# Last layer's feed-forward on the latent stream: normalised input built once, paired up-projections read from PSUM

A Trainium2 kernel in Tile, reviewed for correctness before it was run.

## The reference

~~~python
import math
import jax, jax.numpy as jnp
from jax import lax
import numpy as np
D_MODEL = 1024
BATCH = 1
SEQ = 256
DEPTH = 4
GRID_W = 64
CTX_LEN = 256
N_MIXERS = 3
CHUNK = 128
EPS = 1e-6
CM_WIDTH = 2 * D_MODEL
CM_GROUPS = 8
LRU_WIDTH = D_MODEL
LRU_HEADS = 4
LRU_BLOCK = LRU_WIDTH // LRU_HEADS
LRU_CONV = 4
LRU_PAD = (2, 1)
LRU_C = 8.0
MLSTM_HEADS = 4
MLSTM_QK = D_MODEL // 2
MLSTM_V = D_MODEL
MLSTM_DK = MLSTM_QK // MLSTM_HEADS
MLSTM_DV = MLSTM_V // MLSTM_HEADS
FFN_HIDDEN = (8 * D_MODEL // 3) // 128 * 128
FFN_CONV = 3
N_CM = (DEPTH + 2) // 3
N_LRU = (DEPTH + 1) // 3
N_ML = DEPTH // 3
kernel_name = "hybrid_chunkmlp_rglru_mlstm_prefix_dit"
def rms_norm(x, g):
    xf = x.astype(jnp.float32)
    y = xf * lax.rsqrt(jnp.mean(xf * xf, axis=-1, keepdims=True) + EPS)
    return (y * g.astype(jnp.float32)).astype(x.dtype)
def layer_norm(x, g, b):
    xf = x.astype(jnp.float32)
    mu = jnp.mean(xf, axis=-1, keepdims=True)
    var = jnp.mean(jnp.square(xf - mu), axis=-1, keepdims=True)
    y = (xf - mu) * lax.rsqrt(var + EPS)
    return (y * g.astype(jnp.float32) + b.astype(jnp.float32)).astype(x.dtype)
def modulate(h, shift, scale):
    return h * (1.0 + scale) + shift
def dwconv1d(x, w, pad):
    return lax.conv_general_dilated(x, w[:, None, :].astype(x.dtype), (1,), [pad],
                                    dimension_numbers=('NWC', 'WIO', 'NWC'),
                                    feature_group_count=x.shape[-1])
def dwconv2d(x, w):
    return lax.conv_general_dilated(x, w[:, :, None, :].astype(x.dtype), (1, 1), [(1, 1), (1, 1)],
                                    dimension_numbers=('NHWC', 'HWIO', 'NHWC'),
                                    feature_group_count=x.shape[-1])
def chunk_mlp(h, w_in, b_in, v_g, v_b, w_s, b_s, w_out):
    bsz, t, _ = h.shape
    z = jax.nn.gelu(h @ w_in + b_in)
    u, v = jnp.split(z, 2, axis=-1)
    v = layer_norm(v, v_g, v_b)
    v = v.reshape(bsz, t // CHUNK, CHUNK, CM_GROUPS, CM_WIDTH // CM_GROUPS)
    s = jnp.einsum('gpq,bnqgc->bnpgc', w_s, v) + jnp.transpose(b_s)[:, :, None]
    return (u * s.reshape(bsz, t, CM_WIDTH)) @ w_out
def _linear_combine(e1, e2):
    a1, b1 = e1
    a2, b2 = e2
    return a1 * a2, a2 * b1 + b2
def rglru_scan(xr, w_rg, b_rg, w_ig, b_ig, lam, h0):
    bsz, t, w = xr.shape
    xh = xr.reshape(bsz, t, LRU_HEADS, LRU_BLOCK)
    r = jax.nn.sigmoid(jnp.einsum('bthi,hij->bthj', xh, w_rg).reshape(bsz, t, w) + b_rg)
    i = jax.nn.sigmoid(jnp.einsum('bthi,hij->bthj', xh, w_ig).reshape(bsz, t, w) + b_ig)
    log_a = -LRU_C * r * jax.nn.softplus(-lam)
    a = jnp.exp(log_a)
    b = jnp.sqrt(-jnp.expm1(2.0 * log_a)) * (i * xr)
    b = b.at[:, 0].add(a[:, 0] * h0)
    _, hs = lax.associative_scan(_linear_combine, (a, b), axis=1)
    return hs, hs[:, -1]
def lru_mixer(hc, hl, w_in, conv_w, conv_b, w_rg, b_rg, w_ig, b_ig, lam, w_out, ctx_out):
    def branches(h):
        y, xr = jnp.split(h @ w_in, 2, axis=-1)
        xr = dwconv1d(xr, conv_w, LRU_PAD) + conv_b
        return jax.nn.gelu(y), xr.astype(jnp.float32)
    yc, xc = branches(hc)
    yl, xl = branches(hl)
    zero = jnp.zeros((hl.shape[0], LRU_WIDTH), jnp.float32)
    def direction(d, xc_d, xl_d):
        p = (w_rg[d], b_rg[d], w_ig[d], b_ig[d], lam[d])
        hc_d, s_ctx = rglru_scan(xc_d, *p, zero)
        hl_d, _ = rglru_scan(xl_d, *p, s_ctx)
        return hc_d, hl_d
    hcf, hlf = direction(0, xc, xl)
    hcb, hlb = direction(1, jnp.flip(xc, 1), jnp.flip(xl, 1))
    ol = ((hlf + jnp.flip(hlb, 1)).astype(hl.dtype) * yl) @ w_out
    oc = ((hcf + jnp.flip(hcb, 1)).astype(hc.dtype) * yc) @ w_out if ctx_out else None
    return oc, ol
def mlstm_chunked(q, k, v, ig, lf, state):
    bsz, nh, t, _ = q.shape
    dv = v.shape[-1]
    nc = t // CHUNK
    def to_chunks(a):
        return jnp.moveaxis(a.reshape(bsz, nh, nc, CHUNK, *a.shape[3:]), 2, 0)
    causal = jnp.tril(jnp.ones((CHUNK, CHUNK), bool))
    def step(carry, xs):
        C, n, m = carry
        qc, kc, vc, ic, fc = xs
        b = jnp.cumsum(fc, axis=-1)
        dlog = jnp.where(causal, b[..., :, None] - b[..., None, :] + ic[..., None, :], -jnp.inf)
        inter = b + m[..., None]
        m_t = jnp.maximum(inter, jnp.max(dlog, axis=-1))
        dw = jnp.exp(dlog - m_t[..., None])
        iw = jnp.exp(inter - m_t)
        s = jnp.einsum('bhtd,bhsd->bhts', qc, kc) * dw
        num = iw[..., None] * jnp.einsum('bhtd,bhde->bhte', qc, C) + jnp.einsum('bhts,bhse->bhte', s, vc)
        den = iw * jnp.einsum('bhtd,bhd->bht', qc, n) + jnp.sum(s, axis=-1)
        h = num / jnp.maximum(jnp.abs(den), jnp.exp(-m_t))[..., None]
        b_end = b[..., -1]
        wlog = b_end[..., None] - b + ic
        m_new = jnp.maximum(b_end + m, jnp.max(wlog, axis=-1))
        decay = jnp.exp(b_end + m - m_new)
        w = jnp.exp(wlog - m_new[..., None])
        C = decay[..., None, None] * C + jnp.einsum('bhs,bhsd,bhse->bhde', w, kc, vc)
        n = decay[..., None] * n + jnp.einsum('bhs,bhsd->bhd', w, kc)
        return (C, n, m_new), h
    state, hs = lax.scan(step, state, (to_chunks(q), to_chunks(k), to_chunks(v), to_chunks(ig), to_chunks(lf)))
    return jnp.moveaxis(hs, 0, 2).reshape(bsz, nh, t, dv), state
def mlstm_mixer(hc, hl, w_in, b_gate, norm_g, w_out, ctx_out):
    splits = [MLSTM_QK, 2 * MLSTM_QK, 2 * MLSTM_QK + MLSTM_V, 2 * MLSTM_QK + 2 * MLSTM_V]
    def project(h):
        bsz, t, _ = h.shape
        q, k, v, o, g = jnp.split(h @ w_in, splits, axis=-1)
        def heads(a, d):
            return jnp.transpose(a.reshape(bsz, t, MLSTM_HEADS, d), (0, 2, 1, 3)).astype(jnp.float32)
        g = g.reshape(bsz, t, 2, 2, MLSTM_HEADS).astype(jnp.float32) + b_gate.astype(jnp.float32)
        g = jnp.transpose(g, (2, 3, 0, 4, 1))
        return heads(q, MLSTM_DK) * MLSTM_DK ** -0.5, heads(k, MLSTM_DK), heads(v, MLSTM_DV), o, g
    qc, kc, vc, oc_g, gc = project(hc)
    ql, kl, vl, ol_g, gl = project(hl)
    bsz = hl.shape[0]
    zero = (jnp.zeros((bsz, MLSTM_HEADS, MLSTM_DK, MLSTM_DV), jnp.float32),
            jnp.zeros((bsz, MLSTM_HEADS, MLSTM_DK), jnp.float32),
            jnp.zeros((bsz, MLSTM_HEADS), jnp.float32))
    def run(d, rev):
        f = (lambda a: jnp.flip(a, axis=2)) if rev else (lambda a: a)
        hc_d, st = mlstm_chunked(f(qc), f(kc), f(vc), f(gc[d, 0]), f(jax.nn.log_sigmoid(gc[d, 1])), zero)
        hl_d, _ = mlstm_chunked(f(ql), f(kl), f(vl), f(gl[d, 0]), f(jax.nn.log_sigmoid(gl[d, 1])), st)
        return f(hc_d), f(hl_d)
    hcf, hlf = run(0, False)
    hcb, hlb = run(1, True)
    def readout(hf, hb, o, dtype):
        h = hf + hb
        h = h * lax.rsqrt(jnp.mean(h * h, axis=-1, keepdims=True) + EPS)
        b_, _, t, _ = h.shape
        h = (jnp.transpose(h, (0, 2, 1, 3)).reshape(b_, t, MLSTM_V) * norm_g).astype(dtype)
        return (jax.nn.sigmoid(o) * h) @ w_out
    ol = readout(hlf, hlb, ol_g, hl.dtype)
    oc = readout(hcf, hcb, oc_g, hc.dtype) if ctx_out else None
    return oc, ol
def conv_ffn(h, w_up, conv_w, conv_b, w_down, on_grid):
    bsz, t, _ = h.shape
    z = h @ w_up
    if on_grid:
        rows = t // GRID_W
        z = dwconv2d(z.reshape(bsz, rows, GRID_W, z.shape[-1]), conv_w).reshape(bsz, t, z.shape[-1])
    else:
        z = dwconv1d(z, conv_w[FFN_CONV // 2], (1, 1))
    g, u = jnp.split(z + conv_b, 2, axis=-1)
    return (jax.nn.silu(g) * u) @ w_down
def setup_inputs(seed: int = 0) -> dict:
    key = jax.random.key(seed)
    ks = iter(jax.random.split(key, 48))
    D = D_MODEL
    F = FFN_HIDDEN
    def nrm(shape, scale):
        return jax.random.normal(next(ks), shape, jnp.float32) * scale
    def gain(shape):
        return 1.0 + nrm(shape, 0.02)
    x = nrm((BATCH, SEQ, D), 1.0)
    c = nrm((BATCH, D), 1.0)
    ctx = nrm((BATCH, CTX_LEN, D), 1.0)
    c_ctx = nrm((D,), 1.0)
    norm1_g = gain((DEPTH, D))
    norm2_g = gain((DEPTH, D))
    mod_w = nrm((DEPTH, D, 6 * D), 0.5 * D ** -0.5)
    mod_b = nrm((DEPTH, 6 * D), 0.02)
    ffn_w_up = nrm((DEPTH, D, 2 * F), D ** -0.5)
    ffn_conv_w = nrm((DEPTH, FFN_CONV, FFN_CONV, 2 * F), 1.0 / FFN_CONV)
    ffn_conv_b = nrm((DEPTH, 2 * F), 0.02)
    ffn_w_down = nrm((DEPTH, F, D), F ** -0.5)
    cm_w_in = nrm((N_CM, D, 2 * CM_WIDTH), D ** -0.5)
    cm_b_in = nrm((N_CM, 2 * CM_WIDTH), 0.02)
    cm_v_g = gain((N_CM, CM_WIDTH))
    cm_v_b = nrm((N_CM, CM_WIDTH), 0.02)
    cm_w_s = nrm((N_CM, CM_GROUPS, CHUNK, CHUNK), CHUNK ** -0.5)
    cm_b_s = 1.0 + nrm((N_CM, CM_GROUPS, CHUNK), 0.02)
    cm_w_out = nrm((N_CM, CM_WIDTH, D), CM_WIDTH ** -0.5)
    lru_w_in = nrm((N_LRU, D, 2 * LRU_WIDTH), D ** -0.5)
    lru_conv_w = nrm((N_LRU, LRU_CONV, LRU_WIDTH), LRU_CONV ** -0.5)
    lru_conv_b = nrm((N_LRU, LRU_WIDTH), 0.02)
    lru_w_rg = nrm((N_LRU, 2, LRU_HEADS, LRU_BLOCK, LRU_BLOCK), LRU_BLOCK ** -0.5)
    lru_b_rg = nrm((N_LRU, 2, LRU_WIDTH), 0.02)
    lru_w_ig = nrm((N_LRU, 2, LRU_HEADS, LRU_BLOCK, LRU_BLOCK), LRU_BLOCK ** -0.5)
    lru_b_ig = nrm((N_LRU, 2, LRU_WIDTH), 0.02)
    p = jax.random.uniform(next(ks), (N_LRU, 2, LRU_WIDTH), jnp.float32, 0.9, 0.999)
    lru_lambda = jnp.log(p) - jnp.log1p(-p)
    lru_w_out = nrm((N_LRU, LRU_WIDTH, D), LRU_WIDTH ** -0.5)
    ml_w_in = nrm((N_ML, D, 2 * MLSTM_QK + 2 * MLSTM_V + 4 * MLSTM_HEADS), D ** -0.5)
    ig_b = nrm((N_ML, 2, 1, MLSTM_HEADS), 0.1)
    fg_b = jax.random.uniform(next(ks), (N_ML, 2, 1, MLSTM_HEADS), jnp.float32, 3.0, 6.0)
    ml_b_gate = jnp.concatenate([ig_b, fg_b], axis=2)
    ml_norm_g = gain((N_ML, MLSTM_V))
    ml_w_out = nrm((N_ML, MLSTM_V, D), MLSTM_V ** -0.5)
    final_norm_g = gain((D,))
    return {"x": x, "c": c, "ctx": ctx, "c_ctx": c_ctx,
            "norm1_g": norm1_g, "norm2_g": norm2_g, "mod_w": mod_w, "mod_b": mod_b,
            "ffn_w_up": ffn_w_up, "ffn_conv_w": ffn_conv_w, "ffn_conv_b": ffn_conv_b, "ffn_w_down": ffn_w_down,
            "cm_w_in": cm_w_in, "cm_b_in": cm_b_in, "cm_v_g": cm_v_g, "cm_v_b": cm_v_b,
            "cm_w_s": cm_w_s, "cm_b_s": cm_b_s, "cm_w_out": cm_w_out,
            "lru_w_in": lru_w_in, "lru_conv_w": lru_conv_w, "lru_conv_b": lru_conv_b,
            "lru_w_rg": lru_w_rg, "lru_b_rg": lru_b_rg, "lru_w_ig": lru_w_ig, "lru_b_ig": lru_b_ig,
            "lru_lambda": lru_lambda, "lru_w_out": lru_w_out,
            "ml_w_in": ml_w_in, "ml_b_gate": ml_b_gate, "ml_norm_g": ml_norm_g, "ml_w_out": ml_w_out,
            "final_norm_g": final_norm_g}
def reference(x, c, ctx, c_ctx, norm1_g, norm2_g, mod_w, mod_b,
              ffn_w_up, ffn_conv_w, ffn_conv_b, ffn_w_down,
              cm_w_in, cm_b_in, cm_v_g, cm_v_b, cm_w_s, cm_b_s, cm_w_out,
              lru_w_in, lru_conv_w, lru_conv_b, lru_w_rg, lru_b_rg, lru_w_ig, lru_b_ig,
              lru_lambda, lru_w_out,
              ml_w_in, ml_b_gate, ml_norm_g, ml_w_out, final_norm_g):
    xl = x
    xc = ctx
    cond_lat = jax.nn.silu(c)
    cond_ctx = jax.nn.silu(c_ctx)
    for l in range(DEPTH):
        kind = l % N_MIXERS
        j = l // N_MIXERS
        last = l == DEPTH - 1
        sh1, sc1, g1, sh2, sc2, g2 = jnp.split((cond_lat @ mod_w[l] + mod_b[l])[:, None, :], 6, axis=-1)
        csh1, csc1, cg1, csh2, csc2, cg2 = jnp.split(cond_ctx @ mod_w[l] + mod_b[l], 6, axis=-1)
        hl = modulate(rms_norm(xl, norm1_g[l]), sh1, sc1)
        if kind == 0:
            cm_args = (cm_w_in[j], cm_b_in[j], cm_v_g[j], cm_v_b[j], cm_w_s[j], cm_b_s[j], cm_w_out[j])
            ol = chunk_mlp(hl, *cm_args)
            oc = None if last else chunk_mlp(modulate(rms_norm(xc, norm1_g[l]), csh1, csc1), *cm_args)
        elif kind == 1:
            hc = modulate(rms_norm(xc, norm1_g[l]), csh1, csc1)
            oc, ol = lru_mixer(hc, hl, lru_w_in[j], lru_conv_w[j], lru_conv_b[j], lru_w_rg[j], lru_b_rg[j],
                               lru_w_ig[j], lru_b_ig[j], lru_lambda[j], lru_w_out[j], not last)
        else:
            hc = modulate(rms_norm(xc, norm1_g[l]), csh1, csc1)
            oc, ol = mlstm_mixer(hc, hl, ml_w_in[j], ml_b_gate[j], ml_norm_g[j], ml_w_out[j], not last)
        ffn_args = (ffn_w_up[l], ffn_conv_w[l], ffn_conv_b[l], ffn_w_down[l])
        xl = xl + g1 * ol
        xl = xl + g2 * conv_ffn(modulate(rms_norm(xl, norm2_g[l]), sh2, sc2), *ffn_args, True)
        if not last:
            xc = xc + cg1 * oc
            xc = xc + cg2 * conv_ffn(modulate(rms_norm(xc, norm2_g[l]), csh2, csc2), *ffn_args, False)
    return rms_norm(xl, final_norm_g)
_drawn_inputs = setup_inputs
def setup_inputs(seed=0):
    import zlib
    import numpy as np
    out = dict(_drawn_inputs(seed))
    spreads = {}
    factors = {'norm1_g': 3.482,
     'norm2_g': 5.463,
     'ffn_conv_b': 5.393,
     'cm_b_in': 5.057,
     'cm_v_g': 8.0,
     'cm_v_b': 8.0,
     'cm_b_s': 8.0,
     'lru_b_rg': 32.779,
     'lru_b_ig': 22.329,
     'ml_norm_g': 64.0,
     'final_norm_g': 8.041,
     'lru_conv_b': 4.725}
    for name, (base, spread) in spreads.items():
        noise = np.random.default_rng([zlib.crc32(name.encode()), seed]).standard_normal(out[name].shape)
        drawn = base * np.exp(spread * noise) if base else spread * noise
        out[name] = __import__('jax').numpy.asarray(drawn.astype(out[name].dtype))
    for name, factor in factors.items():
        out[name] = (out[name] * factor).astype(out[name].dtype)
    return out
~~~

## The kernel before

This version passed the check below.

Parts that the change does not touch are left out, as marked.

~~~python
import numpy as np
from contextlib import ExitStack
import concourse.bass as bass
import concourse.bacc as _bacc
import concourse.tile as _tile
from concourse import mybir
F32 = mybir.dt.float32
F32R = mybir.dt.float32r
BF16 = mybir.dt.bfloat16
I32 = mybir.dt.int32
AF = mybir.ActivationFunctionType
OP = mybir.AluOpType
PSUM = bass.MemoryType.PSUM
P = 128
D = 1024
KT = D // P
T = 256
DEPTH = 4
NM = 3
F = 2688
FT = F // P
CMW = 2048
EPS = 1e-6
RSQRT_SEED = 0x5F3759DF
PCOLS = {}
# ... lines 26 to 31 left out
NPC = _o
CTX, LAT = 0, 1
LRU_ORDER = "x0 x1 g0 x2 s0 y0 g1 x3 s1 y1 g2 p0 s2 y2 y3 p1 g3 s3 y4 y5 y6 y7 p2 p3".split()
STG = (2, 2, 2, 3, 2, 3)
MV = ((1, 0), (2, 4), (3, 5))
PR = (2, 1.7, 0, 2.2, 0, 4, 0, 2.2, 0, 2.7, 0, 0, 0)
KO = (2, 8, 3)
NHP = 700
HOLD = 3
LEAD = 2
# ... lines 42 to 44 left out
def _body(es, tc, nc, a):
    const = es.enter_context(tc.tile_pool(name="const", bufs=1))
    slot = es.enter_context(tc.tile_pool(name="slot", bufs=28))
    mwp = es.enter_context(tc.tile_pool(name="mwp", bufs=3))
    wraw = es.enter_context(tc.tile_pool(name="wraw", bufs=3))
    whip = es.enter_context(tc.tile_pool(name="whip", bufs=4))
    tmp = es.enter_context(tc.tile_pool(name="tmp", bufs=2))
    small = es.enter_context(tc.tile_pool(name="small", bufs=2))
    psp = es.enter_context(tc.tile_pool(name="psp", bufs=8, space=PSUM))
    V, S, G, PE, SP = nc.vector, nc.scalar, nc.gpsimd, nc.tensor, nc.sync
    def psum():
        return psp.tile([P, 512], F32, tag="ps", name="ps")
    def big(shape, dt=F32, name="T"):
        return slot.tile(shape, dt, tag="T", name=name)
    pc = const.tile([P, NPC], F32, name="pc")
    xs = [const.tile([P, 2 * T], F32, name=f"x{k}") for k in range(KT)]
    ident = const.tile([P, P], F32, name="ident")
    ones = const.tile([P, P], F32, name="ones")
    def diag():
        jp = big([P, P], F32, "jp")
        G.iota(jp, pattern=[[1, P]], base=0, channel_multiplier=-1, allow_small_or_imprecise_dtypes=True)
        return jp
    jp = diag()
    V.tensor_scalar(ident, jp, 0.0, None, op0=OP.is_equal)
    V.memset(ones, 1.0)
    ccp = const.tile([P, KT, 32], F32, name="ccp")
    V.memset(ccp, 0.0)
    sel8 = const.tile([P, 8], F32, name="sel8")
    V.tensor_copy(sel8.rearrange("p (v s b) -> p v s b", v=2, s=2),
                  ident.rearrange("p (v b x) -> p v b x", v=2, b=2)[:, :, :, 0:2].rearrange("p v b s -> p v s b"))
    def after(later, earlier):
        tc.add_manual_dep(later.ins, earlier.ins.name, mybir.DependencyInfo(
# ... lines 77 to 80 left out
    def col(name, i):
        o = PCOLS[name] + i
        return pc[:, o:o + 1]
    mt = {}
    def mod_load(grp, k):
        l, m, half, blk = grp
        raw = mwp.tile([P, D], F32, tag="mw", name="mw")
        src = a["mod_w"][l, m, half, k]
        if blk is None:
            SP.dma_start(raw, src)
        else:
            SP.dma_start(raw[:, :512].rearrange("p (v x) -> p v x", v=2),
                         src.rearrange("p (v b x) -> p v b x", v=2, b=2)[:, :, blk])
        return raw
    mps = [None]
    def mod_mul(raw, grp, k):
        w = 256 if grp[3] is None else 128
        if k == 0:
            mps[0] = psum()
        for q in range(4):
            PE.matmul(mps[0][32 * q:32 * q + 32, :w], ccp[:, k], raw[:, q * w:(q + 1) * w], start=k == 0,
# ... lines 102 to 104 left out
    def mod_columns(grp, ps, w):
        l, m, half, blk = grp
        rows = tmp.tile([P, 256], F32, tag="mrow", name="mrow", bufs=1)
# ... lines 108 to 110 left out
        for t in range(n):
            PE.matmul(tp.rearrange("p (c t) -> p c t", t=n)[:, :, t], rows[:, t * P:(t + 1) * P], sel8,
                      start=t == 0, stop=t == n - 1, skip_group_check=True)
        c = half * 4 + (0 if blk is None else blk * 2)
        for x, v in enumerate(MV[m]):
            if (l, v) not in mod:
                mod[l, v] = const.tile([P, 2, 8], F32, name=f"m{l}{v}")
                for s in range(2):
                    mt[l, s, v] = mod[l, v][:, s]
            f = mod[l, v][:, :, c:c + 2 * n]
            def cols(name, o):
                o += PCOLS[name] + c
                return pc[:, None, o:o + 2 * n].to_broadcast([P, 2, 2 * n])
            V.tensor_tensor(f, tp[:, x * 4 * n:(x + 1) * 4 * n].rearrange("p (s i) -> p s i", s=2),
                            cols("mb", l * 48 + v * 8), op=OP.add)
            if v in (1, 4):
                V.scalar_tensor_tensor(f, f, 1.0, cols("n1" if v == 1 else "n2", l * 8), op0=OP.add, op1=OP.mult)
            if half == 1 and blk != 0:
                ready.add((l, v))
    mod = {}
    jobs = [((l, m, half, None), k) for l in range(DEPTH) for m in range(3) for half in range(2)
            for k in range(KT) if l + m]
    done = [0]
    credit = [0.0]
    ready = set()
    fence, last_act = [None], [None]
    loaded = []
    def pump(n):
# ... lines 139 to 142 left out
    def mod_more():
        if done[0] < len(jobs):
            job = jobs[done[0]]
            loaded.append((mod_load(*job), job))
            done[0] += 1
    def mod_step():
        while len(loaded) < LEAD and done[0] < len(jobs):
            mod_more()
        if loaded:
            raw, job = loaded.pop(0)
            mod_mul(raw, *job)
        mod_more()
    def need(l, v):
        while (l, v) not in ready:
            mod_step()
    wcount = [0]
    lo_mix = [4]
    hi_v = [False]
    def wsplit(src, n):
        raw = wraw.tile([P, D], F32, tag="wr", name="wr")
        SP.dma_start(raw[:, :n], src)
        return split(raw, n)
    def split(raw, n):
        hi = whip.tile([P, D], F32R, tag="wh", name="wh")
        if hi_v[0]:
            V.tensor_copy(hi[:, :n], raw[:, :n])
        else:
            S.activation(hi[:, :n], raw[:, :n], AF.Copy)
        lo = whip.tile([P, D], F32R, tag="wl", name="wl")
        wcount[0] += 1
        e = V if wcount[0] % lo_mix[0] == 0 else G
        e.tensor_tensor(lo[:, :n], raw[:, :n], hi[:, :n].bitcast(F32), op=OP.subtract)
        return hi, lo
    def mm3(out, l2, r2, start, stop):
        (lh, ll), (rh, rl) = l2, r2
        PE.matmul(out, lh, rh, start=start, stop=False)
        PE.matmul(out, lh, rl, start=False, stop=False)
        PE.matmul(out, ll, rh, start=False, stop=stop)
    def pair(t, c0, c1):
        return t[:, 0, c0:c1], t[:, 1, c0:c1]
    def split_act(dst, src, e=G):
        if hi_v[0]:
            V.tensor_copy(dst[:, 0], src)
        else:
            S.activation(dst[:, 0], src, AF.Copy)
        e.tensor_tensor(dst[:, 1], src, dst[:, 0].bitcast(F32), op=OP.subtract)
    def project(src, nkt, rhs, W):
        out = psum()
        done_k = 0
        nch = -(-nkt * P // D)
        per = nkt // nch
        for c in range(nch):
            hi, lo = wsplit(src[:, c * per * P:(c + 1) * per * P], per * P)
            for k in range(per):
                kk = c * per + k
                sl = slice(k * P, (k + 1) * P)
                mm3(out[:, :W], (hi[:, sl], lo[:, sl]), pair(rhs[kk], 0, W), kk == 0, kk == nkt - 1)
        return out
    def project_by_stream(srcs, nkt, rhs, streams, each=None, k_outer=False):
        per = nkt // -(-nkt * P // D)
        outs = [psum() for _ in srcs]
        w = [[wsplit(src[:, c * P:(c + per) * P], per * P) for c in range(0, nkt, per)] for src in srcs]
        for i, s in enumerate(streams):
            order = [(n, kk) for n in range(len(outs)) for kk in range(nkt)]
            if k_outer:
                ko = KO[len(streams) - 1 + i]
                order.sort(key=lambda t: (min(t[1], ko), t[0], t[1]))
            for n, kk in order:
                hi, lo = w[n][kk // per]
                sl = slice(kk % per * P, kk % per * P + P)
                mm3(outs[n][:, i * T:i * T + T], (hi[:, sl], lo[:, sl]), pair(rhs[kk], i * T, i * T + T),
                    kk == 0, kk == nkt - 1)
                if each and kk == nkt - 1:
                    each(n, outs[n], s)
        return outs
    def rsqrt(dst, src, n, scale):
        v = small.tile([P, 8], F32, tag="rv", name="rv")
        ops = [V.tensor_scalar(v[:, :n], src, scale, EPS, op0=OP.mult, op1=OP.add)]
        y = small.tile([P, 8], F32, tag="ry", name="ry")
        t = small.tile([P, 8], F32, tag="rt", name="rt")
        ops.append(V.tensor_scalar(y[:, :n].bitcast(I32), v[:, :n].bitcast(I32), 1, None, op0=OP.logical_shift_right))
        ops.append(V.tensor_scalar(y[:, :n].bitcast(I32), y[:, :n].bitcast(I32), -1, RSQRT_SEED, op0=OP.mult, op1=OP.add))
        Y, X, A = y[:, :n], t[:, :n], v[:, :n]
        ops.append(V.tensor_tensor(X, Y, Y, op=OP.mult))
        ops.append(V.scalar_tensor_tensor(X, X, -1.0, A, op0=OP.mult, op1=OP.mult))
        ops.append(V.scalar_tensor_tensor(X, X, 10.0 / 3.0, X, op0=OP.add, op1=OP.mult))
        ops.append(V.scalar_tensor_tensor(Y, X, 5.0, Y, op0=OP.add, op1=OP.mult))
        ops.append(V.tensor_tensor(X, Y, Y, op=OP.mult))
        ops.append(V.scalar_tensor_tensor(X, X, -0.5 * 0.375 ** 3, A, op0=OP.mult, op1=OP.mult))
        ops.append(V.scalar_tensor_tensor(dst, X, 1.5 * 0.375, Y, op0=OP.add, op1=OP.mult))
        return ops
    ahead = [None]
    E2 = T + 2
    def start_ahead(l, which):
        va, vb = (1, 0) if which == 1 else (4, 3)
        need(l, va)
        need(l, vb)
        A, B = mt[l, LAT, va], mt[l, LAT, vb]
        hu = []
        for k in range(KT):
            t = big([P, 2, E2], F32R, "hu")
            b = B[:, k:k + 1].to_broadcast([P, 2])
            G.tensor_copy(t[:, 0, T:], b)
            G.tensor_tensor(t[:, 1, T:], b, t[:, 0, T:].bitcast(F32), op=OP.subtract)
            hu.append(t)
        ahead[0] = (A, hu)
    def fill_ahead(k):
        A, hu = ahead[0]
        xc, a1 = xs[k][:, T:], A[:, k:k + 1]
        S.activation(hu[k][:, 0, :T], xc, AF.Copy, scale=a1)
        V.scalar_tensor_tensor(hu[k][:, 1, :T], xc, a1, hu[k][:, 0, :T].bitcast(F32), op0=OP.mult, op1=OP.subtract)
    def project_ahead(srcs):
        _, hu = ahead[0]
        ahead[0] = None
        outs = [psum() for _ in srcs]
        w = [wsplit(src, D) for src in srcs]
        for kk, (n, (hi, lo)) in [(kk, t) for kk in range(KT) for t in enumerate(w)]:
            sl = slice(kk * P, kk * P + P)
            mm3(outs[n][:, :E2], (hi[:, sl], lo[:, sl]), pair(hu[kk], 0, E2), kk == 0, kk == KT - 1)
        return outs
    def finish_ahead(outs, rb, res, seq):
        rbs = big([P, T], F32, "rbs")
        S.activation(rbs, rb, AF.Copy)
        for z in outs:
            t = big([P, T + 1], F32, "zn")
            S.activation(t[:, T:], z[:, T:T + 1], AF.Copy)
            seq.append(V.tensor_tensor(t[:, :T], z[:, :T], rbs, op=OP.mult))
            res.append((t[:, :T], t[:, T:]))
    acc, parts = {}, {}
    alone = [False]
    def square(k, s):
        c = slice(s * T, s * T + T)
        n = 2 if alone[0] else 1
        if k < n:
            acc[s, k] = tmp.tile([P, T], F32, tag=f"acc{s - k}", name="acc", bufs=1)
            S.activation(acc[s, k], xs[k][:, c], AF.Square)
            parts[s] = [acc[s, k]] if k == 0 else parts[s] + [acc[s, k]]
            return
        q = tmp.tile([P, T], F32, tag="nt", name="sq", bufs=4)
        S.activation(q, xs[k][:, c], AF.Square)
        if k < KT - n:
            (V if alone[0] else G).tensor_tensor(acc[s, k % n], acc[s, k % n], q, op=OP.add)
        else:
            parts[s].append(q)
    def rstd(streams, seq):
        n = 2 * len(streams)
        rb = psum()
        p = rb[:, :4] if n == 4 else rb[:, T:T + 4]
        for i, s in enumerate(streams):
            for q in parts[s]:
                for t in range(2):
                    o = p[:, 2 * i + t:2 * i + t + 1]
                    PE.matmul(o, q[:, t * P:(t + 1) * P], ones[:, :1], start=i == t == 0 and q is parts[s][0],
                              stop=q is parts[s][-1], skip_group_check=True)
        r = small.tile([P, 4], F32, tag="rs", name="rs")
        seq.extend(rsqrt(r[:, :n], p[:, :n], n, 1.0 / D))
        for i in range(n):
            PE.matmul(rb[:, i * P:(i + 1) * P], r[:, i:i + 1].to_broadcast([P, P]), ident, start=True, stop=True)
        return {s: rb[:, i * T:i * T + T] for i, s in enumerate(streams)}
    def scale_shift(l, which, s, k, rb, dst, seq):
        va, vb = (1, 0) if which == 1 else (4, 3)
        A, B = mt[l, s, va], mt[l, s, vb]
        t = tmp.tile([P, T], F32, tag="nt", name="nt", bufs=4)
        seq.append(V.scalar_tensor_tensor(t, xs[k][:, s * T:s * T + T], A[:, k:k + 1], rb, op0=OP.mult, op1=OP.mult))
        last_act[0] = S.activation(dst[:, 0], t, AF.Identity, bias=B[:, k:k + 1])
        seq.append(V.scalar_tensor_tensor(dst[:, 1], t, B[:, k:k + 1], dst[:, 0].bitcast(F32),
                                          op0=OP.add, op1=OP.subtract))
    def normed(l, which, streams, h, mid=None):
        need(l, (1, 4)[which - 1])
        need(l, (0, 3)[which - 1])
        off = 0 if len(streams) == 1 else T
        seq = []
        with tc.high_priority(offset=NHP):
            for s in streams:
                rb = rstd([s], seq)[s]
                for k in range(KT):
                    scale_shift(l, which, s, k, rb, h[k][:, :, s * off:s * off + T], seq)
                    if k:
                        seq[-3:-1] = seq[-2:-4:-1]
        if mid:
            mid(rb, seq)
        in_order(seq)
        fence[0] = seq[-1]
    def new_h(streams):
        W = T * len(streams)
        return [big([P, 2, W], F32R, "h") for k in range(KT)]
    def residual(l, v, k, ps, streams, off=None):
        need(l, v)
        if off is None:
            off = 0 if len(streams) == 1 else T
        for s in streams:
            xc = xs[k][:, s * T:s * T + T]
            V.scalar_tensor_tensor(xc, ps[:, s * off:s * off + T], mt[l, s, v][:, k:k + 1], xc,
                                   op0=OP.mult, op1=OP.add)
            square(k, s)
            if ahead[0]:
                fill_ahead(k)
    def out_proj(l, v, srcs, ks, nkt, rhs, streams, tail, npump):
        W = T * len(streams)
        if len(streams) == 1:
            tail = 0
        m = len(ks) - tail
        for i in range(m):
            ps = project(srcs[i], nkt, rhs, W)
            residual(l, v, ks[i], ps, streams)
            pump(npump)
        if tail:
            project_by_stream(srcs[m:], nkt, rhs, streams,
                              lambda n, out, s: residual(l, v, ks[m + n], out, [s], T))
            pump(npump * tail)
    def ffn(l, streams, npump):
        W = T * len(streams)
        cv = tmp.tile([P, 420], F32, tag="cv", name="cv", bufs=1)
        SP.dma_start(cv, a["conv"][l])
        names = [(0, 0), (1, 0), (0, 1)][:STG[3] if len(streams) == 2 else 2]
        Z = {}
        late = ahead[0] is not None
        if late:
            h = ahead[0][1]
            zz = project_ahead([a["w_up"][l, u * FT + i] for u, i in names])
            seq = []
            with tc.high_priority(offset=NHP):
                rb = rstd(streams, seq)[LAT]
                rbs = big([P, T], F32, "rbs")
                S.activation(rbs, rb, AF.Copy)
            in_order(seq)
            fence[0] = seq[-1]
        else:
            h = new_h(streams)
            normed(l, 2, streams, h)
            zz = project_by_stream([a["w_up"][l, u * FT + i] for u, i in names], KT, h, streams, k_outer=True)
        for nm, z in zip(names, zz):
            Z[nm] = z
        def scaled(z):
            t = big([P, T + 1], F32, "zn")
            S.activation(t[:, T:], z[:, T:E2 - 1], AF.Copy)
            V.tensor_tensor(t[:, :T], z[:, :T], rbs, op=OP.mult)
            S.activation(t[:, :T], t[:, :T], AF.Identity, bias=t[:, T:])
            return t
        def conv(z, i):
            o = tmp.tile([P, W], F32, tag="cvo", name="cvo", bufs=4)
            def w(tap):
                return cv[:, tap * 42 + i:tap * 42 + i + 1]
            S.activation(o, z[:, :W], AF.Identity, bias=w(9), scale=w(4))
            if len(streams) == 2:
                V.scalar_tensor_tensor(o[:, 1:T], z[:, 0:T - 1], w(3), o[:, 1:T], op0=OP.mult, op1=OP.add)
                V.scalar_tensor_tensor(o[:, 0:T - 1], z[:, 1:T], w(5), o[:, 0:T - 1], op0=OP.mult, op1=OP.add)
            zl = z[:, W - T:W].rearrange("p (r c) -> p r c", r=4)
            ol = o[:, W - T:W].rearrange("p (r c) -> p r c", r=4)
            for tap in (0, 1, 2, 3, 5, 6, 7, 8):
                dr, dc = tap // 3 - 1, tap % 3 - 1
                r0, r1 = max(0, -dr), min(4, 4 - dr)
                c0, c1 = max(0, -dc), min(64, 64 - dc)
                od = ol[:, r0:r1, c0:c1]
                V.scalar_tensor_tensor(od, zl[:, r0 + dr:r1 + dr, c0 + dc:c1 + dc], w(tap), od,
                                       op0=OP.mult, op1=OP.add)
            return o
        n_on = 4 if len(streams) == 2 else 8
        per = 512 // W
        accs, hid = [], []
        def down(*ii):
            w = [wsplit(a["w_dn"][l, i, :, :n_on * P], n_on * P) for i in ii]
            for n, (i, (hi, lo)) in [(n, t) for n in range(n_on) for t in zip(ii, w)]:
                o = accs[n // per][:, (n % per) * W:(n % per) * W + W]
                sl = slice(n * P, n * P + P)
                rh, rl = pair(hid[i], 0, W)
                first = i == 0 and n % per == 0
                PE.matmul(o, hi[:, sl], rh, start=first, stop=False, skip_group_check=True)
                PE.matmul(o, hi[:, sl], rl, start=False, stop=False, skip_group_check=True)
                PE.matmul(o, lo[:, sl], rh, start=False, stop=i == FT - 1, skip_group_check=True)
        LAG = 2 if len(streams) == 2 else 5
        lo_mix[0] = 10 ** 6 if len(streams) == 2 else 8
        def up(u, i):
            z = Z[u, i] if (u, i) in Z else project(a["w_up"][l, u * FT + i], KT, h, E2 if late else W)
            return scaled(z) if late else z
        nxt = (up(0, 0), up(1, 0)) if late else None
        for i in range(FT):
            if late:
                (zg, zu), nxt = nxt, (up(0, i + 1), up(1, i + 1)) if i + 1 < FT else None
            else:
                zg = up(0, i)
                zu = up(1, i)
            g = conv(zg, i)
            u = conv(zu, FT + i)
            S.activation(g, g, AF.Silu)
            gu = V.tensor_tensor(g, g, u, op=OP.mult)
            if i <= HOLD:
                fence[0] = gu
            hd = big([P, 2, W], F32R, "hid")
            split_act(hd, g, V if len(streams) == 1 and i == FT - 1 else G)
            hid.append(hd)
            if i == LAG:
                accs.extend(psum() for _ in range(n_on // per))
            if i >= LAG:
                down(i - LAG)
            if i >= HOLD:
                pump(npump[0] * (HOLD + 1 if i == HOLD else 1))
        last = 2 if len(streams) == 2 else 2
        for i in range(FT - LAG, FT - last):
            down(i)
        if l == 2:
            start_ahead(3, 1)
        down(*range(FT - last, FT))
        lo_mix[0] = 2
        with tc.high_priority(offset=300):
            for n in range(n_on):
                residual(l, 5, n, accs[n // per][:, (n % per) * W:(n % per) * W + W], streams)
        ks = list(range(n_on, KT))
        out_proj(l, 5, [a["w_down"][l, k - 4] for k in ks], ks, FT, hid, streams, STG[0], npump[1])
        lo_mix[0] = 4
    def chunk_mlp(l, j, streams, npump):
        W = T * len(streams)
        ntt = W // P
        h = new_h(streams)
        v = {}
        st = small.tile([P, 4, 4, 6], F32, tag="bnst", name="bnst", bufs=1)
        def evacuate(c, pss):
            bv = tmp.tile([P, 512], F32, tag="cvo", name="bv", bufs=4)
            SP.dma_start(bv, bass.AP(tensor=a["cm_bv"].tensor, offset=a["cm_bv"][j, c].offset, ap=[[0, P], [1, 512]]))
            for t in range(ntt):
                if t % 2 == 0:
                    v[t // 2, c] = big([P, 2, 512], F32, "v")
                vt = v[t // 2, c][:, t % 2]
                V.tensor_tensor(vt, pss[t], bv, op=OP.add)
                S.activation(vt, vt, AF.Gelu_apprx_tanh)
                V.bn_stats(st[:, t, c], vt)
            pump(npump[0])
        prod, U = [], {}
        def gelu_u(i, pu, b):
            if i % 2 == 0:
                U["t"] = big([P, 2, W], F32, "u")
            U[i] = U["t"][:, i % 2]
            S.activation(U[i], pu[:, :W], AF.Gelu_apprx_tanh, bias=b)
        res = []
        if l == 0:
            first(h, evacuate, gelu_u)
        else:
            zz = project_ahead([a["cm_wu"][j, i] for i in range(3)]) if ahead[0] else []
            normed(l, 1, streams, h, (lambda rb, seq: finish_ahead(zz, rb, res, seq)) if zz else None)
        ws, bsb, w1 = (big([P, 8, P], F32, n) for n in ("ws", "bsb", "w1"))
        def spatial_load():
            SP.dma_start(ws, a["cm_ws"][j])
            SP.dma_start(bsb, bass.AP(tensor=a["cm_bs"].tensor, offset=a["cm_bs"][j].offset, ap=[[0, P], [P, 8], [1, P]]))
        def spatial():
            for q in range(2):
                p = psum()
                PE.matmul(p, ones, ws[:, q * 4:q * 4 + 4].rearrange("p g q -> p (g q)"), start=True, stop=True)
                S.activation(w1[:, q * 4:q * 4 + 4].rearrange("p g q -> p (g q)"), p, AF.Copy)
        for c in range(1 if l == 0 else 0, 4):
            if c == (1 if l == 0 else 0):
                spatial_load()
            if c == (1 if l == 0 else 3):
                spatial()
            pss = [psum() for t in range(ntt)]
            for q in range(4):
                hi, lo = wsplit(a["cm_wv"][j, c, :, q * 1024:(q + 1) * 1024], 1024)
# ... lines 499 to 508 left out
        mv = small.tile([P, 4, 2], F32, tag="mv", name="mv", bufs=1)
        for t in range(ntt):
            V.bn_aggr(mv[:, t], st[:, t].rearrange("p a b -> p (a b)"))
        rs = small.tile([P, 4], F32, tag="rsv", name="rsv", bufs=1)
        rsqrt(rs[:, :ntt], mv[:, :ntt, 1], ntt, 1.0)
        for c in range(4):
            for t in range(ntt):
                vt = v[t // 2, c][:, t % 2]
                V.tensor_scalar(vt, vt, mv[:, t, 0:1], rs[:, t:t + 1], op0=OP.subtract, op1=OP.mult)
        def gate_u(i):
            if i not in U:
                gelu_u(i, project(a["cm_wu"][j, i], KT, h, W), col("cmb", j * 16 + i))
        def mix(i):
            g = i // 2
            pss = psum()
            c, o = divmod(i * P, 512)
            for t in range(ntt):
                PE.matmul(pss[:, t * P:(t + 1) * P], v[t // 2, c][:, t % 2, o:o + P], ws[:, g], start=True, stop=True)
            rest = tmp.tile([P, P], F32, tag="nt", name="rest", bufs=4)
            V.scalar_tensor_tensor(rest, w1[:, g], col("cmvb", j * 16 + i), bsb[:, g], op0=OP.mult, op1=OP.add)
            sp = tmp.tile([P, 512], F32, tag="cvo", name="cvo", bufs=4)
            V.scalar_tensor_tensor(sp[:, :W].rearrange("p (t q) -> p t q", t=ntt),
                                   pss[:, :W].rearrange("p (t q) -> p t q", t=ntt), col("cmvg", j * 16 + i),
                                   rest[:, None, :].to_broadcast([P, ntt, P]), op0=OP.mult, op1=OP.add)
            V.tensor_tensor(sp[:, :W], sp[:, :W], U[i], op=OP.mult)
            pr = big([P, 2, W], F32R, "prod")
            split_act(pr, sp[:, :W])
            prod.append(pr)
            pump(npump[1])
        LAG = 4
# ... lines 539 to 543 left out
        if l == 3:
            start_ahead(l, 2)
        out_proj(l, 2, [a["cm_wo"][j, k] for k in range(KT)], list(range(KT)), 16, prod, streams, STG[1], npump[2])
    def lru(l, npump):
        W = 2 * T
        streams = [CTX, LAT]
        h = new_h(streams)
        normed(l, 1, streams, h)
        sp = small.tile([P, 16], F32, tag="lsp", name="lsp", bufs=1)
        s8 = small.tile([P, 16], F32, tag="ls8", name="ls8", bufs=1)
        lam = pc[:, PCOLS["lam"]:PCOLS["lam"] + 16]
        V.scalar_tensor_tensor(sp, lam, -1.0, lam, op0=OP.mult, op1=OP.max)
        with tc.issue_after(last_act[0].ins):
            S.activation(sp, sp, AF.Exp, scale=-1.0)
            S.activation(sp, sp, AF.Ln, bias=1.0)
        V.tensor_scalar(s8, lam, -1.0, 0.0, op0=OP.mult, op1=OP.max)
        V.tensor_tensor(sp, sp, s8, op=OP.add)
        V.tensor_scalar(s8, sp, 4.0, None, op0=OP.mult)
        V.tensor_scalar(sp, sp, -8.0, None, op0=OP.mult)
        prod = [None] * 8
        hi_v[0] = True
        lo_mix[0] = 10 ** 6
        ms = tc.manual_schedule(engines={mybir.EngineType.Activation})
        ms.__enter__()
        XR, X2, HS, RI = {}, {}, {}, {}
        zx = project_by_stream([a["l_wx"][i] for i in range(STG[4])], KT, h, streams, k_outer=True)
        def part_x(hd):
            xo = big([P, 2, W], F32, "xo")
            XR[hd], X2[hd] = [], []
            for q in range(2):
                i = hd * 2 + q
                z = zx[i] if i < len(zx) else project(a["l_wx"][i], KT, h, W)
                o = xo[:, q]
                def cw(tap):
                    return col("lcw", tap * 8 + i)
                S.activation(o, z, AF.Identity, bias=col("lcb", i), scale=cw(2))
                for tap, dt in ((0, -2), (1, -1), (3, 1)):
                    o3 = o.rearrange("p (s t) -> p s t", s=2)
# ... lines 582 to 586 left out
                split_act(xx, o)
                XR[hd].append(o)
                X2[hd].append(xx)
        def part_g(hd):
            x2 = X2[hd]
            rr, ii, rbs = {}, {}, {}
            for d in range(2):
                hi, lo = wsplit(a["l_wg"][hd, d], 1024)
                rb_, ib_ = big([P, 2, W], F32, "rr"), big([P, 2, W], F32, "ii")
                rbs[d] = rb_
                for gt in range(2):
                    for q in range(2):
                        i = hd * 2 + q
                        p = psum()
                        for k in range(2):
                            o = gt * 512 + q * 256 + k * 128
                            mm3(p, (hi[:, o:o + P], lo[:, o:o + P]), pair(x2[k], 0, W), k == 0, k == 1)
                        t = (rb_ if gt == 0 else ib_)[:, q]
                        S.activation(t, p, AF.Sigmoid, bias=col("lbr" if gt == 0 else "lbi", d * 8 + i))
                        if gt == 1:
                            V.tensor_tensor(t, t, XR[hd][q], op=OP.mult)
                        (rr if gt == 0 else ii)[d, q] = t
            RI[hd] = rr, ii, rbs
        def part_s(hd):
            rr, ii, rb = RI[hd]
            th = [big([P, 2, W], F32, "th") for d in range(2)]
            for d in range(2):
                for q in range(2):
                    i = d * 8 + hd * 2 + q
                    S.activation(th[d][:, q], rr[d, q], AF.Tanh, scale=s8[:, i:i + 1])
                V.tensor_scalar(th[d], th[d], 1e-37, None, op0=OP.max)
            for d in range(2):
                S.activation(th[d], th[d], AF.Ln)
# ... lines 620 to 640 left out
        Y = {}
        def part_y(i):
            z = project(a["l_wy"][i], KT, h, W)
            if i % 2 == 0:
                Y["t"] = big([P, 2, W], F32, "ly")
# ... lines 646 to 654 left out
        for step in LRU_ORDER:
            f = {"x": part_x, "g": part_g, "s": part_s, "y": part_y, "p": part_p}[step[0]]
            f(int(step[1]))
        ms.__exit__(None, None, None)
        hi_v[0] = False
        lo_mix[0] = 4
        out_proj(l, 2, [a["l_wo"][k] for k in range(KT)], list(range(KT)), KT, prod, streams, STG[2], npump[1])
    def mlstm(l, npump):
        W = 2 * T
        h = new_h([CTX, LAT])
        normed(l, 1, [CTX, LAT], h)
        hl = [t[:, :, T:W] for t in h]
        zk = project_by_stream([a["m_wk"][n] for n in range(STG[5])], KT, h, [CTX, LAT], k_outer=True)
        NR = 36
        p = psum()
        hi, lo = wsplit(a["m_wg"], 800)
        for k in range(KT):
# ... lines 672 to 675 left out
        t0 = big([NR, W], F32, "t0")
        S.activation(ig, p[:NR], AF.Identity, bias=col("gb", 0)[:NR])
        S.activation(lf, p[64:64 + NR], AF.Identity, bias=col("gb", 0)[64:64 + NR])
        V.scalar_tensor_tensor(t0, lf, -1.0, lf, op0=OP.mult, op1=OP.max)
        S.activation(t0, t0, AF.Exp, scale=-1.0)
        S.activation(t0, t0, AF.Ln, bias=1.0)
        V.tensor_scalar(lf, lf, 0.0, None, op0=OP.min)
        V.tensor_tensor(lf, lf, t0, op=OP.subtract)
        fc = big([NR, W], F32, "fc")
        gm = big([NR, 2, T], F32, "gm")
# ... lines 686 to 696 left out
        scan(fc, lf, t0, 0.0, OP.add)
        V.tensor_tensor(ig, ig, fc, op=OP.subtract)
        scan(mx, t0, ig, 0.0, OP.max)
        V.tensor_copy(gm[:, 0], mx[:, T:W])
        V.tensor_tensor(gm[:, 1], fc[:, T:W], mx[:, T:W], op=OP.add)
        S.activation(gm[:, 1], gm[:, 1], AF.Exp, scale=-1.0)
        V.tensor_copy(gx[:, 0], gm)
        V.tensor_tensor(gx[:, 1], gm, gx[:, 0].bitcast(F32), op=OP.subtract)
        km, qm = [], []
        for n in range(4):
            z = zk[n] if n < len(zk) else project(a["m_wk"][n], KT, h, W)
            if n % 2 == 0:
                kt = big([P, 2, W], F32, "km")
            S.activation(kt[:, n % 2], z, AF.Copy)
            km.append(kt[:, n % 2])
        for n in range(4):
            z = project(a["m_wq"][n], KT, hl, T)
            if n == 0:
                qt = big([P, 4, T], F32, "qm")
            S.activation(qt[:, n], z[:, :T], AF.Copy, scale=float(P) ** -0.5)
            qm.append(qt[:, n])
        sel = big([NR, 8, P], F32R, "sel")
        for d in range(2):
# ... lines 720 to 723 left out
        jp = diag()
        V.tensor_scalar(mk[:, 0], jp, 0.0, None, op0=OP.is_ge)
        V.tensor_scalar(mk[:, 1], jp, 0.0, None, op0=OP.is_le)
        v = {}
        def values(c):
            pss = [psum() for t in range(4)]
            for q in range(4):
                hi, lo = wsplit(a["m_wv"][c, :, q * 1024:(q + 1) * 1024], 1024)
# ... lines 732 to 744 left out
        SC, WT, EN = {}, {}, {}
        def spans(d):
            return [(0, T), (0, T)] + ([(0, T), (P, T)] if d == 0 else [(0, P), (0, T)])
        def out_gate(i):
            z = project(a["m_wo_g"][i], KT, hl, T)
            S.activation(og[i // 4][:, i % 4], z[:, :T], AF.Copy)
        def scores(n):
            SC[n] = big([P, 4, T], F32, "sc")
            for st in range(4):
                p = psum()
                PE.matmul(p[:, :T], km[n][:, st * P:(st + 1) * P], qm[n], start=True, stop=True)
                S.activation(SC[n][:, st], p[:, :T], AF.Copy)
        def weights(u):
            n, d = divmod(u, 2)
            r = d * 32 + n
            mb = psum()
            for x in range(2):
                PE.matmul(mb, sel[:, d * 4 + n], gx[:, x].rearrange("p a b -> p (a b)"), start=x == 0, stop=x == 1)
            w = WT[u] = big([P, 4, T], F32, "w")
            e = EN[u] = big([P, 2, T], F32, "en")
            for st, (c0, c1) in enumerate(spans(d)):
                g = gcol[:, st, r:r + 1]
                ws = w[:, st, c0:c1]
                if st >= 2:
                    dg = (st - 2) * P
                    V.tensor_scalar(ws, mb[:, c0:c1], g, 0.0, op0=OP.subtract, op1=OP.max)
                    S.activation(ws, ws, AF.Exp, scale=-1.0)
                    V.tensor_tensor(w[:, st, dg:dg + P], w[:, st, dg:dg + P], mk[:, d], op=OP.mult)
# ... lines 773 to 780 left out
        def read(u):
# ... lines 782 to 790 left out
            dn = tmp.tile([P, T], F32, tag="nt", name="dn", bufs=4)
# ... lines 792 to 794 left out
            for j in range(2):
# ... lines 796 to 798 left out
                else:
                    t = tmp.tile([P, T], F32, tag="nt", name="nt", bufs=4)
                    V.tensor_tensor(t, nd[j][:, :T], dn, op=OP.mult)
                    (V if u > 5 else G).tensor_tensor(hh, hh, t, op=OP.add)
        SR = {}
        srs = small.tile([P, 4, 2], F32, tag="rs8", name="rs8", bufs=1)
# ... lines 805 to 815 left out
        def gated(n):
# ... lines 817 to 819 left out
            for j in range(2):
                i = n * 2 + j
                t = tmp.tile([P, T], F32, tag="nt", name="nt", bufs=4)
# ... lines 823 to 877 left out
    BOTH, ONLY = [CTX, LAT], [LAT]
# ... lines 879 to 882 left out
    for k in range(KT):
        SP.dma_start(xs[k], a["x"][k])
        q = tmp.tile([P, 512], F32, tag="cvo", name="sq", bufs=4)
# ... lines 886 to 892 left out
    def first(h, evacuate, gelu_u):
        r = small.tile([P, 4], F32, tag="rs", name="rs")
# ... lines 895 to 900 left out
        rb = [tmp.tile([P, T], F32, tag=f"acc{s}", name="rb", bufs=1) for s in BOTH]
# ... lines 902 to 944 left out
    for k in range(0, KT, 2):
        t = tmp.tile([P, 2, T], F32, tag="cvo", name="fin", bufs=4)
# ... lines 947 to 949 left out
def _wst(w):
    K, N = w.shape
    return w.reshape(K // P, P, N // P, P).transpose(2, 1, 0, 3).reshape(N // P, P, K)
def _wmv(w):
    K, N = w.shape
# ... lines 955 to 1005 left out
def kernel(**inputs):
# ... lines 1007 to 1009 left out
    aps = {k: nc.dram_tensor(k, v.shape, mybir.dt.from_np(v.dtype), kind="ExternalInput").ap()
           for k, v in arrays.items()}
    aps["out"] = nc.dram_tensor("out_0_dram", (KT, P, T), F32, kind="ExternalOutput").ap()
# ... lines 1013 to 1018 left out
~~~

## The change

In the last layer's feed-forward, only the first two index pairs of the up-projection still run ahead of the row normalisation. While they run, the normalised and shifted activation is built once into four packed slots. All later up-projections then need no per-output rescaling. Each gate/up pair shares one PSUM bank that the convolution reads directly, and the scratch for the normalisation and for SiLU also moves into PSUM.

~~~diff
--- before.py
+++ after.py
@@ -185,10 +185,11 @@
             V.tensor_copy(dst[:, 0], src)
         else:
             S.activation(dst[:, 0], src, AF.Copy)
         e.tensor_tensor(dst[:, 1], src, dst[:, 0].bitcast(F32), op=OP.subtract)
-    def project(src, nkt, rhs, W):
-        out = psum()
+    def project(src, nkt, rhs, W, out=None):
+        if out is None:
+            out = psum()
         done_k = 0
         nch = -(-nkt * P // D)
         per = nkt // nch
         for c in range(nch):
@@ -353,19 +354,31 @@
     def ffn(l, streams, npump):
         W = T * len(streams)
         cv = tmp.tile([P, 420], F32, tag="cv", name="cv", bufs=1)
         SP.dma_start(cv, a["conv"][l])
-        names = [(0, 0), (1, 0), (0, 1)][:STG[3] if len(streams) == 2 else 2]
+        names = [(0, 0), (1, 0), (0, 1), (1, 1)][:STG[3] if len(streams) == 2 else 4]
         Z = {}
         late = ahead[0] is not None
         if late:
-            h = ahead[0][1]
             zz = project_ahead([a["w_up"][l, u * FT + i] for u, i in names])
             seq = []
+            hn = [big([P, 2, 2, T], F32R, "hn") for k in range(0, KT, 2)]
+            h = [hn[k // 2][:, k % 2] for k in range(KT)]
             with tc.high_priority(offset=NHP):
                 rb = rstd(streams, seq)[LAT]
                 rbs = big([P, T], F32, "rbs")
                 S.activation(rbs, rb, AF.Copy)
+                A, B = mt[l, LAT, 4], mt[l, LAT, 3]
+                for k in range(KT):
+                    if k % 2 == 0:
+                        ts = psum().rearrange("p (k t) -> p k t", k=2)
+                    t = ts[:, k % 2]
+                    seq.append(V.scalar_tensor_tensor(t, xs[k][:, T:], A[:, k:k + 1], rbs, op0=OP.mult, op1=OP.mult))
+                    S.activation(h[k][:, 0], t, AF.Identity, bias=B[:, k:k + 1])
+                    seq.append(V.scalar_tensor_tensor(h[k][:, 1], t, B[:, k:k + 1], h[k][:, 0].bitcast(F32),
+                                                      op0=OP.add, op1=OP.subtract))
+                    if k % 2:
+                        seq[-3:-1] = seq[-2:-4:-1]
             in_order(seq)
             fence[0] = seq[-1]
         else:
             h = new_h(streams)
@@ -412,21 +425,30 @@
                 PE.matmul(o, lo[:, sl], rh, start=False, stop=i == FT - 1, skip_group_check=True)
         LAG = 2 if len(streams) == 2 else 5
         lo_mix[0] = 10 ** 6 if len(streams) == 2 else 8
         def up(u, i):
-            z = Z[u, i] if (u, i) in Z else project(a["w_up"][l, u * FT + i], KT, h, E2 if late else W)
-            return scaled(z) if late else z
-        nxt = (up(0, 0), up(1, 0)) if late else None
+            if late and (u, i) in Z:
+                return scaled(Z[u, i])
+            return Z[u, i] if (u, i) in Z else project(a["w_up"][l, u * FT + i], KT, h, W)
+        def up_pair(i):
+            if (0, i) in Z:
+                return up(0, i), up(1, i)
+            z = psum()
+            for u in range(2):
+                project(a["w_up"][l, u * FT + i], KT, h, W, z[:, u * T:u * T + T])
+            return z[:, :T], z[:, T:]
+        nxt = up_pair(0) if late else None
         for i in range(FT):
             if late:
-                (zg, zu), nxt = nxt, (up(0, i + 1), up(1, i + 1)) if i + 1 < FT else None
+                (zg, zu), nxt = nxt, up_pair(i + 1) if i + 1 < FT else None
             else:
                 zg = up(0, i)
                 zu = up(1, i)
             g = conv(zg, i)
             u = conv(zu, FT + i)
-            S.activation(g, g, AF.Silu)
-            gu = V.tensor_tensor(g, g, u, op=OP.mult)
+            sg = zg if late and (0, i) not in Z else g
+            S.activation(sg, g, AF.Silu)
+            gu = V.tensor_tensor(g, sg, u, op=OP.mult)
             if i <= HOLD:
                 fence[0] = gu
             hd = big([P, 2, W], F32R, "hid")
             split_act(hd, g, V if len(streams) == 1 and i == FT - 1 else G)
~~~

## The check

The check is the build for the chip, then a run in the instruction-level simulator with its race detector on. The run must end, and the outputs must be finite and agree with the reference within bounds. The ways it can end:

A. it passes
B. a data race: two accesses to the same memory (SBUF, PSUM or DRAM) that nothing orders, a PSUM bank conflict among them
C. a semaphore race: a wait that different increments can meet, or an increment or clear that is not ordered with a wait and can change what the wait sees
D. deadlock or hang: instructions wait on each other for ever, whether the build finds the cycle, the simulator stops, or the run times out
E. NaN or inf turns up in an output or on the way
F. wrong values: finite, but they differ from the reference by more than the check allows
G. a read of memory that was never written or still holds another tile's data, or an access out of bounds
H. the build refuses the kernel: no space, an operand or instruction that the hardware rules do not allow, or a check of the builder such as low-precision accumulation
I. the chip stops the program with an error

## The review, before the run

**Order of the normalisation scratch: least trusted place.** The new loop puts two `t` halves into one bank: `ts = psum().rearrange("p (k t) -> p k t", k=2)`, `t = ts[:, k % 2]`. Call the three instructions of trip k:
- A_k: VectorE writes `t`.
- S_k: ScalarE reads `t` into `h[k][:, 0]`.
- B_k: VectorE reads `t` into `h[k][:, 1]`.

They are traced A0 S0 B0 A1 S1 B1. Tile orders PSUM accesses within one tile by whole bank, not by column. A1 writes the bank that S0 and B0 read, so A1 gets a write-after-read edge on both.

At odd k, `seq[-3:-1] = seq[-2:-4:-1]` turns `[A0, B0, A1, B1]` into `[A0, A1, B0, B1]`. `in_order(seq)` then makes each entry follow the one before, so B0 must follow A1. The bank edge says A1 follows B0, and together they form a cycle inside the first pair.

`normed` uses the same swap safely. There each `t` is its own SBUF tile of tag `nt` with four buffers, so A_{k+1} shares no bytes with B_k. Swapping at even k would have crossed two banks; swapping at odd k stays inside one. The change passes only if same-engine accesses to disjoint columns of one bank get no edge. No visible line shows such an exemption.

**PSUM slots (8).** Four `zz`, one `rb` and three `ts` fill all eight. The fourth `ts` needs one slot back. `rb` is freed by the copy into `rbs`, which A0 needs anyway, so there is no slot deadlock. From `i == LAG` (5) there are four `accs` and about two `z`, which fits. The l=3 modulation jobs finish in `start_ahead(3, 2)`, so `mps` holds nothing.

**Weight buffers.** `project_ahead` with four sources keeps four `wh` and four `wl` live. `whip` has `bufs=4` per tag, an exact fit, and nothing else requests a split in between.

**SBUF slots (28).** During `out_proj`, `prod` takes 16 and `hu` 8. `rbs` and the four `hn` are first written after the last residual, when `prod` is free. `hn` is 2·2·256·4 = 4096 bytes, the size of the existing largest tile. `hid[i]` is released by `down(i)`. Safe.

**Two groups in one bank.** `up_pair` completes the first half before `start` on the second. The Trainium skill's PSUM page says a starting matmul clears the written-bits of the bank and leaves the data, so the finished half survives. `project_by_stream` already does this with its two streams.

**Reads of z.** Both halves are written before either `conv` is traced, so bank ordering puts the reads after both. ScalarE reading one part of a bank and VectorE another already occurs in `scaled`, where the bank ordering keeps the two reads apart. SiLU into `zg` is traced after both convolutions, so it waits for the reads of the up half. That costs time, not correctness.

**Operand rules.** VectorE and ScalarE write fp32 to PSUM, which is allowed. Each VectorE instruction has at most one PSUM tensor input: `t` with `h`, `sg` with `u`, `zl` with `od`.

**Uninitialised reads.** `h[k]` is filled in both planes for all eight k before `project` reads it. `scaled` still reads column T of a 258-wide result.

**Numerics.** `A = mt[l, LAT, 4]`, `B = mt[l, LAT, 3]` and `xs[k][:, T:]` match `scale_shift`. h = x·A·rstd + B is split into high and low parts, so dropping the later rescale is correct. Indices 0 and 1 still go through `scaled`.

**Other paths.** Two-stream layers keep `names[:3]`, `up` and SiLU in place. `project` without `out` is unchanged.

The one suspicion no line closes is the A1/B0 cycle, which the build should meet when neither instruction becomes ready.

A 27%, B 4%, C 1%, D 59%, E 1%, F 3%, G 2%, H 3%, I 0%
Forecast: D.

## The result

The version deadlocked.

~~~text
DeadlockException: Deadlock detected!
Tile cv_17442 (needed by I-17443, InstDMACopy from kernel.py::357) is waiting for a slot of tag 'cv' (without tag= or offset=, a tile's tag is its name) of pool 'tmp' (bufs=1); all of that tag's slots are held by cv_13145.
Tile wh_13546 (needed by I-13547, InstActivation from kernel.py::170) is waiting for a slot of tag 'wh' (without tag= or offset=, a tile's tag is its name) of pool 'whip' (bufs=4); all of that tag's slots are held by wh_13374, wh_13404, wh_13460, wh_13490.
Tile wr_13660 (needed by I-13661, InstDMACopy from kernel.py::163) is waiting for a slot of tag 'wr' (without tag= or offset=, a tile's tag is its name) of pool 'wraw' (bufs=3); all of that tag's slots are held by wr_13544, wr_13574, wr_13630.
If the tiles on a line above must be live at the same time, raise bufs= for their tag or give some of them another tag.
  line 1035, in kernel: with _tile.TileContext(nc, schedule_with_timeline_sim=True) as tc:
~~~

## The repair

A later version passed the same check. Against the failing version:

~~~diff
--- before.py
+++ after.py
@@ -361,28 +361,21 @@
         if late:
             zz = project_ahead([a["w_up"][l, u * FT + i] for u, i in names])
             seq = []
             hn = [big([P, 2, 2, T], F32R, "hn") for k in range(0, KT, 2)]
             h = [hn[k // 2][:, k % 2] for k in range(KT)]
             with tc.high_priority(offset=NHP):
                 rb = rstd(streams, seq)[LAT]
                 rbs = big([P, T], F32, "rbs")
                 S.activation(rbs, rb, AF.Copy)
-                A, B = mt[l, LAT, 4], mt[l, LAT, 3]
                 for k in range(KT):
-                    if k % 2 == 0:
-                        ts = psum().rearrange("p (k t) -> p k t", k=2)
-                    t = ts[:, k % 2]
-                    seq.append(V.scalar_tensor_tensor(t, xs[k][:, T:], A[:, k:k + 1], rbs, op0=OP.mult, op1=OP.mult))
-                    S.activation(h[k][:, 0], t, AF.Identity, bias=B[:, k:k + 1])
-                    seq.append(V.scalar_tensor_tensor(h[k][:, 1], t, B[:, k:k + 1], h[k][:, 0].bitcast(F32),
-                                                      op0=OP.add, op1=OP.subtract))
-                    if k % 2:
+                    scale_shift(l, 2, LAT, k, rb, h[k], seq)
+                    if k:
                         seq[-3:-1] = seq[-2:-4:-1]
             in_order(seq)
             fence[0] = seq[-1]
         else:
             h = new_h(streams)
             normed(l, 2, streams, h)
             zz = project_by_stream([a["w_up"][l, u * FT + i] for u, i in names], KT, h, streams, k_outer=True)
         for nm, z in zip(names, zz):
             Z[nm] = z
~~~

## Why

**The fault.** Three lines of the new loop conflict:

- `ts = psum().rearrange("p (k t) -> p k t", k=2)` at even k, with `t = ts[:, k % 2]`, puts the scratch of two k values into one PSUM bank.
- `seq[-3:-1] = seq[-2:-4:-1]` under `if k % 2:` swaps the middle two of the last four entries.
- `in_order(seq)` then chains the list.

Let A_k be the VectorE write of `t`, and B_k the VectorE read of `t` into `h[k][:, 1]`. At k = 1 the list ends A0, B0, A1, B1 and becomes A0, A1, B0, B1, so B0 must follow A1. In trace order, B0 reads the bank before A1 writes it. Tile serialises this same-bank pair within one tile, so A1 must follow B0. Neither can start. Pairs 2/3, 4/5 and 6/7 have the same form.

**How the message comes about.** Tile and instruction numbers run in trace order, and they can be counted out. One `project` with `out` given takes 30 numbers: six for `wsplit` and 24 matmuls. Each of the late trips i = 1 to 3 takes 86, the pump of trip 3 adding nothing:

- 60 for the two projections and 1 for `z = psum()`;
- 20 for two `conv` calls;
- 5 for SiLU, product, `hd` and its split.

The spacings match: wr_13544 to wr_13574 is 30, and wh_13374 to wh_13460 to wh_13546 is 86 each. Counting on from cv_13145, with four square-sum tiles in `rstd`, lands on wh_13374 for the first weight of `up_pair(2)`.

In code order:

- cv_13145 comes first.
- wh_13374 and wh_13404 belong to `up_pair(2)`; wh_13460 and wh_13490 to `up_pair(3)`.
- wr_13544, wh_13546 and wr_13574 belong to `up_pair(4)`.
- wr_13630 and wr_13660 belong to `up_pair(5)`.
- cv_17442 belongs to a later `ffn` call.

The matmuls of `up_pair(2)` need `h[0][:, 1]`, which B0 never writes, so its weights stay held, and those of `up_pair(3)` behind them. wh_13546 waits for those four. The `wr` tiles waiting to be split stay held, so wr_13660 waits. The `conv` calls that read cv_13145 for pairs 2 and later never finish, so cv_17442 waits.

Every listed waiter stands after its holders in the code. The holders' last uses stand before the waiters too, so the listed waits form no cycle of their own; the root is an ordering cycle that the message does not print. Neither tag `ps` nor tag `T` is listed, which speaks against a shortage of PSUM banks or big slots. The message's advice about `bufs=` would give the later tiles room but leave A1 and B0 stuck (not run).

**The repair.** `scale_shift(l, 2, LAT, k, rb, h[k], seq)` allocates `t` as a separate SBUF tile of tag `nt`, `bufs=4`. A_{k+1} and B_k then share no tile, so the swap adds no contrary edge. The swap stays, and now runs at every k from 1. This removes the cycle rather than hiding it.

Reading `rb` instead of `rbs` as the row factor, taking A and B inside `scale_shift`, and setting `last_act` there have no part in the cycle. The four outputs run ahead, `up_pair`, `hn` and SiLU into `zg` were left unchanged and pass.

**What is not settled.** The body of `in_order` is left out; the argument takes it as a chain, as its name and its use in `normed` suggest. The repair replaces the scratch and the swap condition together, so no run isolates the edge between A1 and B0. Keeping `ts` and dropping only the swap should also build (not run). That the stuck `ffn` is layer 2's is inferred: it is late and single-stream, and another `ffn` follows it.

## On a chip

The build finds the cycle and no program results, so nothing reaches a chip. A1 and B0 both run on VectorE and touch disjoint columns, so the page's cross-engine collision rule does not cover that pair. The same bank ordering also keeps A1's write off ScalarE's read of the first half, and the Trainium skill's page "PSUM — Partial Sum Buffer" measures a ScalarE read against a VectorE write in one bank and quadrant as a collision error.

## The review in hindsight

The forecast was right, and the deciding step was to set the traced order beside the swapped one: "`in_order(seq)` then makes each entry follow the one before, so B0 must follow A1. The bank edge says A1 follows B0". The comparison with `normed`, whose `nt` tiles are separate, named the very form that the repair took. The PSUM slot count that found no shortage agrees with a report that lists no `ps` tile.

One real flaw lies in the setting. The review placed the late path in the last layer only, as the description of the change does, and argued "The l=3 modulation jobs finish in `start_ahead(3, 2)`, so `mps` holds nothing." The tool's numbers put the stuck loop in an earlier late `ffn`, since cv_17442 comes after it, so that line does not cover the call that failed. Whatever makes that call late is not among the printed lines, so the review could hardly have named it. The condition `late = ahead[0] is not None` names no layer, however, and the slot count could have been made for any latent-only call.

## What to carry to other kernels

When scratch moves from separate SBUF tiles into halves of one PSUM bank, draw the dependency edges again by bank, not by column. Then check every hand-made order against them: a reordering that was legal between separate tiles can run against the trace order within one bank. If every slot waiter in a deadlock report stands after its holder's last use in the code, look for an ordering cycle upstream before raising `bufs=`.
